# A change to a kernel

A Trainium2 kernel in raw Bass for eight cores. Each change is traced through the code before it is run; then its result is given, and at the end why.

## The inputs

From the reference program:

~~~python
D_MODEL = 1024
BATCH = 8
SEQ = 2048
DEPTH = 1
N_HEADS = 8
HEAD_DIM = 128
ATTN_WIDTH = N_HEADS * HEAD_DIM
CONV_WIDTH = D_MODEL
CONV_K = 3
MOBA_BLOCK = 256
MOBA_TOPK = 3
QUERY_CHUNK = 64
D_FF = 2816
LN_EPS = 1e-5
ALPHA = (2.0 * DEPTH) ** 0.25
BETA = (8.0 * DEPTH) ** -0.25
SPLITS = (ATTN_WIDTH, 2 * ATTN_WIDTH, 3 * ATTN_WIDTH,
          3 * ATTN_WIDTH + CONV_WIDTH, 3 * ATTN_WIDTH + 2 * CONV_WIDTH,
          3 * ATTN_WIDTH + 3 * CONV_WIDTH)
PROJ_COLS = 3 * ATTN_WIDTH + 3 * CONV_WIDTH + 2 * D_MODEL
def setup_inputs(seed: int = 0) -> dict:
    key = jax.random.key(seed)
    ks = jax.random.split(key, 20)
    nrm = jax.random.normal
    L = DEPTH
    x = nrm(ks[0], (BATCH, SEQ, D_MODEL), jnp.float32)
    ffn1_w_up = nrm(ks[1], (L, D_MODEL, 2 * D_FF), jnp.float32) * D_MODEL ** -0.5
    ffn1_w_down = nrm(ks[2], (L, D_FF, D_MODEL), jnp.float32) * (D_FF ** -0.5 * BETA)
    ln1_g = 1.0 + 0.02 * nrm(ks[3], (L, D_MODEL), jnp.float32)
    ln1_b = 0.02 * nrm(ks[4], (L, D_MODEL), jnp.float32)
    col_scale = jnp.ones((PROJ_COLS,), jnp.float32).at[2 * ATTN_WIDTH:3 * ATTN_WIDTH].set(BETA)
    w_in = nrm(ks[5], (L, D_MODEL, PROJ_COLS), jnp.float32) * D_MODEL ** -0.5 * col_scale
    b_gate = 0.1 * nrm(ks[6], (L, 2 * D_MODEL), jnp.float32)
    conv_w = nrm(ks[7], (L, CONV_K, CONV_WIDTH), jnp.float32) * CONV_K ** -0.5
    conv_b = 0.02 * nrm(ks[8], (L, CONV_WIDTH), jnp.float32)
    w_proj_attn = nrm(ks[9], (L, ATTN_WIDTH, D_MODEL), jnp.float32) * ATTN_WIDTH ** -0.5
    w_proj_conv = nrm(ks[10], (L, CONV_WIDTH, D_MODEL), jnp.float32) * CONV_WIDTH ** -0.5
    w_out = nrm(ks[11], (L, D_MODEL, D_MODEL), jnp.float32) * (D_MODEL ** -0.5 * BETA)
    ln2_g = 1.0 + 0.02 * nrm(ks[12], (L, D_MODEL), jnp.float32)
    ln2_b = 0.02 * nrm(ks[13], (L, D_MODEL), jnp.float32)
    ffn2_w_up = nrm(ks[14], (L, D_MODEL, 2 * D_FF), jnp.float32) * D_MODEL ** -0.5
    ffn2_w_down = nrm(ks[15], (L, D_FF, D_MODEL), jnp.float32) * (D_FF ** -0.5 * BETA)
    ln3_g = 1.0 + 0.02 * nrm(ks[16], (L, D_MODEL), jnp.float32)
    ln3_b = 0.02 * nrm(ks[17], (L, D_MODEL), jnp.float32)
    return {"x": x, "ffn1_w_up": ffn1_w_up, "ffn1_w_down": ffn1_w_down,
            "ln1_g": ln1_g, "ln1_b": ln1_b, "w_in": w_in, "b_gate": b_gate,
            "conv_w": conv_w, "conv_b": conv_b, "w_proj_attn": w_proj_attn,
            "w_proj_conv": w_proj_conv, "w_out": w_out, "ln2_g": ln2_g, "ln2_b": ln2_b,
            "ffn2_w_up": ffn2_w_up, "ffn2_w_down": ffn2_w_down,
            "ln3_g": ln3_g, "ln3_b": ln3_b}
~~~

## The kernel

This version passes the check below. Parts that the changes do not touch are left out, as marked.

~~~python
from contextlib import ExitStack
import numpy as np
import concourse.bass as bass
import concourse.mybir as mybir
from concourse.bass_utils import run_bass_kernel_spmd
F32 = mybir.dt.float32
BF16 = mybir.dt.bfloat16
ALU = mybir.AluOpType
AF = mybir.ActivationFunctionType
AX = mybir.AxisListType
D = 1024
S = 2048
T = 512
NT = S // T
DFF = 2816
NJ = DFF // 128
NH = 8
ALPHA = 2.0 ** 0.25
LN_EPS = 1e-5
EPS_S = LN_EPS / (ALPHA * ALPHA)
C_FFN = 0.5 / ALPHA
C_MIX = 1.0 / ALPHA
# ... lines 23 to 40 left out
    kind = unit[0]
    if kind == "U":
        _, t, w, j, u = unit
        b0 = (2 * j + u) * 8
        return "U%d" % w, range(b0, b0 + 8)
    if kind == "D":
        _, t, w, n = unit
        return "D%d" % w, range(n * 22, n * 22 + 22)
    if kind in ("K", "Q", "W"):
# ... lines 50 to 53 left out
        _, t, c, p = unit
        return "C", range((3 * c + p) * 8, (3 * c + p) * 8 + 8)
    if kind in ("GA", "PP"):
# ... lines 57 to 63 left out
def pack_weights(inp):
# ... lines 65 to 68 left out
    def group(stage, b0, W, col0, nk):
        for k in range(nk):
            put(stage, b0 + k, W[k * 128:(k + 1) * 128, col0:col0 + 128])
# ... lines 72 to 87 left out
    for c in range(8):
# ... lines 89 to 91 left out
        for u in range(2):
            group("GP", 8 * GP_POS["GA", c, u], w_in, 6144 + 1024 * u + c * 128, 8)
            W = inp["w_proj_attn" if u == 0 else "w_proj_conv"][0]
# ... lines 95 to 103 left out
    return np.ascontiguousarray(np.concatenate(parts, axis=1))
NV = 96
V_LN = [(0, 8), (16, 24), (32, 40)]
V_BG = 48
V_CW = (64, 72, 80)
V_CB = 88
NCST = 256 + 64
def pack_cst():
# ... lines 112 to 116 left out
    pb = np.zeros((2, 4, 8), np.float32)
    for ti in range(2):
        for sub in range(4):
            blk = 2 * (ti + 2) + sub // 2
            pb[ti, sub, blk] = -NEG
# ... lines 122 to 129 stand in the diff
    return 4 * t + s + 1
def row_pieces(t, s):
# ... lines 132 to 145 stand in the diff
def turns_of(t, s):
    n = row_chunks(t, s)
    return [range(c, min(c + 8, n)) for c in range(0, n, 8)]
# ... lines 149 to 158 stand in the diff
    for i in sorted(pieces):
        out += pieces[i]
    return out
HELD = 4
def mixed(convs, ups):
    out = []
    convs, ups = list(convs), list(ups)
    step = max(1, len(ups) // max(1, len(convs)))
# ... lines 167 to 182 left out
def stage_rows(t):
    rows = rows_of(t)
    fill = fill_of(t)
    weight = [22 if u[0] == "D" else 0 if u[0][0] == "L" else 8 for u in fill]
    total = sum(weight)
# ... lines 188 to 227 stand in the diff
        if t >= 2:
# ... lines 229 to 234 stand in the diff
        gp = [(k, t, c, u) for (k, c, u) in GP_ORDER]
        tail = []
        for x in last:
            tail += x + [gp.pop(0)]
        if t < 3:
            gp = with_norm(gp, t + 1, 0, 0, 2)
        out += tail + gp
# ... lines 242 to 248 stand in the diff
PANEL_NO = {}
PANEL_END = {}
# ... lines 251 to 258 left out
class Signals:
# ... lines 260 to 264 left out
    def sig(self, name, *key):
        self.count[name] += 1
        self.values[(name,) + key] = self.count[name]
        return self.handle[name], 1
# ... lines 269 to 272 left out
    def at(self, name, *key):
        if self.known is None:
# ... lines 275 to 281 stand in the diff
def build_program(table):
    nc = bass.Bass("TRN2", target_bir_lowering=False)
    xT = nc.dram_tensor("xT", [D, S], F32, kind="ExternalInput").ap()
    wpk = nc.dram_tensor("wpk", [PANELS * 128 * 2048], F32, kind="ExternalInput").ap()
    vecd = nc.dram_tensor("vec", [128, NV], F32, kind="ExternalInput").ap()
# ... lines 287 to 291 left out
    with ExitStack() as es:
        def sb(name, shape, dt):
            return es.enter_context(nc.sbuf_tensor(name, shape, dt))
# ... lines 295 to 301 stand in the diff
        qa = sb("qa", [128, NH, T], BF16)
# ... lines 303 to 309 stand in the diff
        ub = [sb("ub%d" % i, [128, T + 2], F32) for i in range(2)]
        sh = sb("sh", [128, T], F32)
        sa = sb("sa", [128, T], F32)
        uhalo = sb("uhalo", [128, 8, 2], F32)
        vec = sb("vecs", [128, NV], F32)
        hb = sb("hb", [128, 16], F32)
        past = sb("past", [128, 2, 4, 8], F32)
        identb = sb("identb", [128, 128], BF16)
# ... lines 318 to 323 left out
        ksum = sb("ksum", [128, NH, 8], F32)
        kmT = sb("kmT", [128, NH, 8], BF16)
        bm = [sb("bm%d" % i, [128, 8], F32) for i in range(2)]
# ... lines 327 to 339 stand in the diff
            base = xf3 if t == 3 and li > 0 else xf
            return base[:, c * T:(c + 1) * T]
        def back(t, c):
            return xf3[:, c * T:(c + 1) * T] if t == 3 else hF[:, 8 + 2 * c:10 + 2 * c, :].rearrange("p a s -> p (a s)").bitcast(F32)
# ... lines 344 to 347 left out
        def merged(t, c):
            return hF[:, c, :] if t < 3 else xb[0][:, c, :]
# ... lines 350 to 354 left out
        bank_of = {}
        freed_by = {}
        def take_bank(key, b, *freed):
            before = freed_by.get(b, ())
            freed_by[b] = freed
            bank_of[key] = b
            return b, before
# ... lines 362 to 368 stand in the diff
                return take_bank(key, b, *freed)
            def open_bank(before):
                for f in before:
                    e.wait_ge(*at(*f))
            here = {"panel": -1}
            def weight(unit, i):
                blk = blocks_of(unit)[1][i]
# ... lines 376 to 380 left out
            def group(unit, b, rhs, first=None):
                _, blocks = blocks_of(unit)
                last = len(blocks) - 1
                for i in range(len(blocks)):
                    gi, w, c0 = weight(unit, i)
                    if first:
                        first(i)
                    ins = e.matmul(pbk[b][:, :], lhsT=w[:, c0:c0 + 128], rhs=rhs(i), start=(i == 0), stop=(i == last))
                    if i == last:
                        ins.then_inc(*sig("mm", *unit))
                    if PANEL_END[gi] == (unit, i):
                        if i < last:
                            ins.then_inc(*sig("mm", "panel", gi))
                            panel_freed[gi] = ("mm", "panel", gi)
                        else:
                            panel_freed[gi] = ("mm",) + unit
            def up(t, w, j, u):
                unit = ("U", t, w, j, u)
# ... lines 399 to 405 stand in the diff
                if j == 0 and u == 0:
                    if w == 1 and t == 0:
                        def first(k):
                            if k % 2 == 0:
                                e.wait_ge(*at("xbq%d" % (k // 2)))
                    elif w == 1:
                        e.wait_ge(*at("xbl%d" % t))
                    else:
                        def first(k):
                            e.wait_ge(*at("xbn", t, 1, k))
                group(unit, b, lambda k: xb[t % 2][:, k, :], first)
            def down(t, w, n):
# ... lines 418 to 426 stand in the diff
                    b, before = any_bank(("LM", t, li, m), ("lnd", t, li, "mean" if m == 0 else "var"))
                    open_bank(before)
                    e.wait_ge(*at("acc", t, li, 7, m))
                    e.matmul(pbk[b][:, :], lhsT=onesf[:], rhs=a, start=True, stop=True).then_inc(*sig("mm", "LM", t, li, m))
            def keys(t, h):
                unit = ("K", t, h)
                b, before = any_bank(unit, ("kt", t, h), ("ks", t, h))
                open_bank(before)
                def first(k):
                    if h == 0:
                        e.wait_ge(*at("xbn", t, 0, k))
# ... lines 438 to 457 left out
            def gate_scores(t):
# ... lines 459 to 463 left out
                for sub in range(4):
                    for h in range(NH):
                        j = sub * 8 + h
                        ins = e.matmul(pbk[b][:, j * 8:(j + 1) * 8], lhsT=qa[:, h, sub * 128:(sub + 1) * 128],
                                       rhs=kmT[:, h, :], start=True, stop=True)
                ins.then_inc(*sig("mm", "GS", t))
            def scores(t, h, s, half):
                if (h, s, half) == (0, 0, 0):
                    e.wait_ge(*at("qv", t, NH - 1))
                    e.wait_ge(*at("kt", t, NH - 1))
                    if t == 0:
# ... lines 475 to 489 stand in the diff
                    else:
                        e.matmul(pbk[b][:, 0:n], lhsT=q, rhs=kt(h)[:, k0:k0 + n], start=True, stop=False, skip_group_check=True)
                        e.matmul(pbk[b][:, n - 128:n], lhsT=identb[:], rhs=trineg[:], start=False, stop=True,
                                 skip_group_check=True).then_inc(*sig("mm", *key))
            def turn(t, h, s, half):
                chunks = turns_of(t, s)[half]
# ... lines 496 to 525 stand in the diff
                open_bank(before)
                group(unit, b, lambda k: xb[t % 2][:, k, :])
            def gate(t, c, u):
                unit = ("GA", t, c, u)
                b, before = any_bank(unit, ("sga", t, c, u))
                open_bank(before)
                group(unit, b, lambda k: xb[t % 2][:, k, :])
            def project(t, c, u):
# ... lines 534 to 549 stand in the diff
                if kind == "U":
                    up(*x[1:])
                elif kind == "D":
# ... lines 553 to 559 left out
                elif kind == "V":
                    values(*x[1:])
# ... lines 562 to 581 stand in the diff
                    gate(*x[1:])
                elif kind == "PP":
# ... lines 584 to 587 left out
        def _(e):
# ... lines 589 to 592 left out
            def up_gate(t, w, j):
                i = j % 3
                e.wait_ge(*at("mm", "U", t, w, j, 0))
# ... lines 596 to 602 stand in the diff
            def square(kind, t, w, n):
                _, li = stat_after((kind, t, w))
# ... lines 605 to 609 left out
            def norm_scale(t, li):
                _, a2 = accs(t, li)
                e.wait_ge(*at("lnd", t, li, "var"))
                e.activation(out=a2, in_=a2, func=AF.Ln, bias=epst[:, 0:1], scale=1.0).then_inc(*sig("rstd", t, li, 0))
                e.wait_ge(*at("rstd", t, li, 0))
                e.activation(out=a2, in_=a2, func=AF.Exp, scale=-0.5).then_inc(*sig("rstd", t, li, 1))
            def norm_out(t, li, c):
# ... lines 617 to 625 stand in the diff
            def keys(t, h):
                e.wait_ge(*at("mm", "K", t, h))
# ... lines 628 to 635 stand in the diff
                e.wait_ge(*at("bias", t, h, s))
# ... lines 637 to 657 stand in the diff
                    e.wait_ge(*at("mm", "C", t, c, 0))
                    wait_free("sh")
                    free["sh"] = ("ub", t, c)
                    e.copy(out=sh[:], in_=pbk[bank_of["C", t, c, 0]][:, :]).then_inc(*sig("cvh", t, c))
                elif p == 1:
                    wait_free(("ub", c % 2))
# ... lines 664 to 686 left out
            for x in PLAN:
# ... lines 688 to 690 left out
                elif kind == "D":
                    square("D", x[1], x[2], x[3])
                elif kind == "W":
# ... lines 694 to 701 stand in the diff
                    values(*x[1:3])
                elif kind == "EX":
                    exps(*x[1:])
# ... lines 705 to 711 stand in the diff
                    gate(*x[1:])
        @block.vector
        def _(e):
# ... lines 715 to 729 stand in the diff
                    return
                e.wait_ge(*at("sq", t, li, n))
                if n == 1:
                    e.tensor_tensor(out=a2, in0=sq(0)[:], in1=sq(1)[:], op=ALU.add).then_inc(*sig("acc", t, li, 1, 1))
# ... lines 734 to 736 left out
            def resid(kind, t, w, n):
                _, li = stat_after((kind, t, w))
                a1, _ = accs(t, li)
                x = old = xfc(t, li, n)
                if kind == "W":
                    key, coef = ("W", t, n), 0.5 * C_MIX
                    old = back(t, n)
                    e.wait_ge(*at("mm", *key))
                    e.wait_ge(*at("rl%d" % n, t))
# ... lines 746 to 752 stand in the diff
                                       op1=ALU.add).then_inc(*sig("resid", kind, t, w, n))
                e.wait_ge(*at("resid", kind, t, w, n))
                if n == 1:
                    e.tensor_tensor(out=a1, in0=xfc(t, li, 0), in1=x, op=ALU.add).then_inc(*sig("acc", t, li, 1, 0))
# ... lines 757 to 767 left out
                e.tensor_scalar(out=a1, in0=pbk[bank_of["LM", t, li, 0]][:, :], scalar1=1.0 / D, scalar2=None,
                                op0=ALU.mult).then_inc(*sig("lnd", t, li, "mean"))
# ... lines 770 to 773 left out
                e.scalar_tensor_tensor(out=a2, in0=pbk[bank_of["LM", t, li, 1]][:, :], scalar=1.0 / D, in1=a2,
                                       op0=ALU.mult, op1=ALU.subtract).then_inc(*sig("lnd", t, li, "var"))
# ... lines 776 to 785 left out
                e.tensor_tensor(out=x, in0=x, in1=a2, op=ALU.mult).then_inc(*sig("xhat", t, li, c, 0))
                e.wait_ge(*at("xhat", t, li, c, 0))
                e.tensor_tensor(out=x, in0=x, in1=a1, op=ALU.add).then_inc(*sig("xhat", t, li, c, 1))
            def keys(t, h):
                e.wait_ge(*at("kt", t, h))
                e.tensor_reduce(out=ksum[:, h, 2 * t:2 * t + 2],
                                in_=pbk[bank_of["K", t, h]][:, :].rearrange("p (a b) -> p a b", a=2),
                                axis=AX.X, op=ALU.add).then_inc(*sig("ks", t, h))
            def key_means(t):
                e.wait_ge(*at("ks", t, NH - 1))
                if t == 0:
                    e.wait_ge(*at("setup", "km"))
                e.tensor_scalar(out=kmT[:, :, 2 * t:2 * t + 2], in0=ksum[:, :, 2 * t:2 * t + 2], scalar1=1.0 / 256.0,
                                scalar2=None, op0=ALU.mult).then_inc(*sig("km", t))
            def queries(t, h):
                e.wait_ge(*at("mm", "Q", t, h))
                e.tensor_scalar(out=qa[:, h, :], in0=pbk[bank_of["Q", t, h]][:, :], scalar1=SCALE, scalar2=None,
# ... lines 803 to 810 stand in the diff
                    e.wait_ge(*at("pastl"))
                e.tensor_tensor(out=Gm[:].rearrange("p (a h b) -> p a h b", h=8, b=8),
                                in0=pbk[bank_of["GS", t]][:, 0:256].rearrange("p (a h b) -> p a h b", h=8, b=8),
                                in1=past[:, t - 2, :, :].unsqueeze(2).to_broadcast([128, 4, 8, 8]),
                                op=ALU.add).then_inc(*sig("gsel", t, "Gm"))
                e.wait_ge(*at("gsel", t, "Gm"))
                for j in range(32):
                    e.max(out=top8[:, j, :], in_=Gm[:, j * 8:(j + 1) * 8]).then_inc(*sig("gsel", t, "top", j))
                e.wait_ge(*at("gsel", t, "top", 31))
                e.tensor_tensor(out=blkb[:], in0=Gm[:].rearrange("p (a b) -> p a b", b=8),
                                in1=top8[:, :, 3:4].to_broadcast([128, 32, 8]), op=ALU.is_ge).then_inc(*sig("gsel", t, "sel"))
                e.wait_ge(*at("gsel", t, "sel"))
# ... lines 823 to 866 stand in the diff
                                negate=True).then_inc(*sig("negm", t, h, s, 1))
# ... lines 868 to 892 stand in the diff
                    e.wait_ge(*at("mm", "C", t, c, 1))
                    e.wait_ge(*at("cvh", t, c))
# ... lines 895 to 918 left out
                    e.tensor_tensor(out=merged(t, c), in0=tb[(2 * c) % 4][:], in1=g[:], op=ALU.add).then_inc(*sig("mrg", t, c))
            e.wait_ge(*at("vecl"))
            e.tensor_scalar(out=hb[:], in0=vec[:, V_BG:V_BG + 16], scalar1=0.5, scalar2=None, op0=ALU.mult).then_inc(*sig("cons", "hb"))
            for x in PLAN:
# ... lines 923 to 942 left out
                    values(*x[1:3])
                elif kind == "GS":
# ... lines 945 to 952 stand in the diff
                    conv(*x[1:])
                elif kind == "PP":
                    project(*x[1:])
        @block.gpsimd
        def _(e):
# ... lines 958 to 965 left out
            def load_xb(t):
                if t >= 2:
                    e.wait_ge(*at("mm", "U", t - 2, 2, NJ - 1, 1))
                e.dma_start(out=xb[t % 2][:], in_=xTv[:, :, t * T:(t + 1) * T]).then_inc(*landed("xbl%d" % t))
            for q in range(4):
                if q == 0:
                    feed(0)
                e.dma_start(out=xb[0][:, 2 * q:2 * q + 2, :], in_=xTv[:, 2 * q:2 * q + 2, 0:T]).then_inc(*landed("xbq%d" % q))
            e.memset(onesf[:], 1.0).then_inc(*sig("setup", "ones"))
# ... lines 975 to 980 stand in the diff
            e.dma_start(out=trineg[:], in_=cstd[:, 128:256]).then_inc(*landed("tril"))
            for gi in range(NSLOT, len(PANEL_FEED)):
# ... lines 983 to 1033 left out
    _, table = build_program(None)
# ... lines 1035 to 1040 left out
    B = x.shape[0]
    wp = pack_weights(inputs)
    vec = pack_vec(inputs)
# ... lines 1044 to 1053 left out
~~~

## The check

Each version is built for the chip and then run in the instruction-level simulator with its race detector on. The run must end, and the outputs must be finite and agree with the reference within bounds. A version can fail by a data race, a semaphore race, a deadlock, NaN or inf, wrong values, a read of memory that it has not written, or a refusal by the build. The simulator fills memory that was never written with NaN and refuses most reads of bytes that still belong to an earlier tile.

## Change 1, to the kernel above

~~~diff
--- before.py
+++ after.py
@@ -122,8 +122,8 @@
             pb[ti, sub, blk + 1:] = NEG
     c[:, 256:320] = pb.reshape(1, 64)
     return c
-def tanh_form(t, w):
-    return (t, w) not in ((0, 1), (3, 2))
+def tanh_form(t, w, j):
+    return (t, w) not in ((0, 1), (3, 2)) and ((t, w) != (1, 1) or j >= 8)
 def rows_of(t):
     return [(h, s) for h in range(NH) for s in range(4)]
 def row_chunks(t, s):
@@ -132,14 +132,12 @@
     n = 128 * row_chunks(t, s)
     return [(k, min(512, n - k)) for k in range(0, n, 512)]
 def row_exps(t, s):
-    out = []
-    for p, (k0, n) in enumerate(row_pieces(t, s)):
-        if t < 2:
-            out.append((p, k0, n, 0))
-        else:
-            for k in range(k0, k0 + n, 256):
-                out.append((p, k, min(256, k0 + n - k), k // 256))
-    return out
+    n = 128 * row_chunks(t, s)
+    if t < 2:
+        return [(0, n, 0, 0)]
+    return [(k, min(256, n - k), k // 256, 0 if k < 1024 else 1) for k in range(0, n, 256)]
+def exp_of(t, s, p):
+    return max(i for i, (k, n, _, _) in enumerate(row_exps(t, s)) if k < 512 * p + 512)
 def score_halves(t, s):
     n = len(row_pieces(t, s))
     return range(0, min(2, n)), range(2, n)
@@ -149,10 +147,12 @@
 def stage_ffn(t, w):
     out = [("U", t, w, j, u) for j in range(NJ) for u in range(2)]
     return out + [("D", t, w, n) for n in range(8)]
-def with_norm(units, t, li, at, step):
+def with_norm(units, t, li, at, step, rows=True):
     pieces = {at: [("LM", t, li)], at + 1: [("LR", t, li)]}
     for c in range(8):
         pieces.setdefault(at + 2 + c * step, []).append(("LX", t, li, c))
+        if rows:
+            pieces[at + 2 + c * step].append(("LF", t, li, c))
     out = []
     for i, x in enumerate(units):
         out += pieces.pop(i, []) + [x]
@@ -188,40 +188,34 @@
     done = 0
     out = []
     def turned(p, half):
+        if half and len(turns_of(t, p[2])) == 1:
+            return []
         return [("T",) + p + (half,), (("TD",) if half == 0 else ("TA",)) + p]
     def product(p):
-        return [("PV", t, p[1], p[2] // 2), ("AO", t, p[1], p[2] // 2)] if p[2] % 2 == 1 else []
-    p = None
-    pending = []
+        return [("PV",) + p, ("DV",) + p]
+    def back(p):
+        return [("OT",) + p] + ([("AO", t, p[1], p[2] // 2)] if p[2] % 2 == 1 else [])
+    p = pp = None
     for r, (h, s) in enumerate(rows):
         mine = []
         while fill and (done < total * (r + 1) / len(rows) or fill[0][0][0] == "L"):
             done += weight.pop(0)
             mine.append(fill.pop(0))
         row = (t, h, s)
-        two = len(row_pieces(t, s)) > 2
         k = max(1, (len(mine) + 1) // 3)
         A, B, C = mine[:k], mine[k:2 * k], mine[2 * k:]
-        out += [("S",) + row + (0,), ("S",) + row + (1,), ("RM",) + row + (0,)]
-        if p:
-            out += [("SC",) + p]
-        out += [("RM",) + row + (1,)]
-        out += A + pending + [("EX",) + row + (0,)]
-        pending = []
-        if p:
-            out += turned(p, 0)
-        out += B + [("EX",) + row + (1,)]
-        if p and len(turns_of(t, p[2])) > 1:
-            out += turned(p, 1)
+        out += [("S",) + row + (0,), ("S",) + row + (1,), ("RM",) + row + (0,), ("RM",) + row + (1,)]
+        out += A + (product(pp) if pp else []) + [("EX",) + row + (0,)]
+        out += turned(p, 0) if p else []
+        out += B + (back(pp) if pp else []) + [("EX",) + row + (1,)]
+        out += turned(p, 1) if p else []
         out += C
-        if p:
-            pending = product(p)
-        p = row
-    last = [[("SC",) + p] + pending, turned(p, 0), turned(p, 1) if len(turns_of(t, p[2])) > 1 else [], product(p)]
+        pp, p = p, row
+    last = [product(pp) + turned(p, 0), back(pp) + turned(p, 1), product(p), back(p)]
     return out + fill, last
 def plan():
     out = stage_ffn(0, 1)
-    out += with_norm([("U", 1, 1, j, u) for j in range(8) for u in range(2)], 0, 0, 3, 1)
+    out += with_norm([("U", 1, 1, j, u) for j in range(8) for u in range(2)], 0, 0, 3, 1, False)
     for t in range(NT):
         kqv = [("K", t, h) for h in range(NH)] + [("Q", t, h) for h in range(NH)]
         kqv += [("V", t, i, sp) for i in range(4) for sp in range(2)]
@@ -229,6 +223,9 @@
             kqv.append(("GS", t))
         if t > 0:
             kqv = with_norm(kqv, t - 1, 1, 3, 2)
+        else:
+            for c in range(8):
+                kqv.insert(9 + 2 * c, ("LF", 0, 0, c))
         out += kqv
         rows, last = stage_rows(t)
         out += [("X", t)] + rows + [("X", None)]
@@ -242,7 +239,7 @@
         out += [("W", t, n) for n in range(8)]
     out += with_norm([("D", 2, 2, n) for n in range(8 - HELD, 8)], 3, 1, 1, 0)
     out += with_norm([x for x in stage_ffn(3, 2)], 2, 2, 4, 2)
-    out += [("LM", 3, 2), ("LR", 3, 2)] + [("LX", 3, 2, c) for c in range(8)]
+    out += [("LM", 3, 2), ("LR", 3, 2)] + [(k, 3, 2, c) for c in range(8) for k in ("LX", "LF")]
     return out
 PLAN = plan()
 PANEL_FEED = []
@@ -275,7 +272,7 @@
             return self.handle[name], 1
         return self.handle[name], self.known[(name,) + key]
 SIGNALS = ["mm", "silu", "gh", "hid", "resid", "sq", "acc", "lnd", "rstd", "xhat", "xbn", "xfn", "kt", "ks", "km", "qv",
-           "vva", "vvd", "gsel", "bmax", "negm", "bias", "expp", "psc", "ta", "td", "ao", "cvh", "halo_in", "ub",
+           "vva", "vvd", "gsel", "bmax", "negm", "bias", "expp", "ta", "td", "rec", "dv", "ao", "cvh", "halo_in", "ub",
            "halo_out", "tapa", "tap", "co", "sga", "gy", "mrg", "setup", "cons", "xfl", "vecl", "identl", "tril", "pastl"] + \
           ["xbl%d" % t for t in range(1, NT)] + ["xbq%d" % q for q in range(4)] + ["slot%d" % i for i in range(NSLOT)] + \
           ["spw%d" % c for c in range(8)] + ["rl%d" % c for c in range(8)] + ["st%d" % c for c in range(8)]
@@ -295,7 +292,7 @@
         G = Signals(nc, es, SIGNALS, table)
         sig, at, landed = G.sig, G.at, G.landed
         KT = sb("KT", [128, NH * S], BF16)
-        VV = sb("VV", [128, S // 128, D], BF16)
+        VV = sb("VV", [128, S // 128, NH, 130], BF16)
         xf = sb("xf", [128, 8 * T], F32)
         xb = [sb("xb%d" % i, [128, 8, T], BF16) for i in range(2)]
         hF = sb("hF", [128, 24, T], BF16)
@@ -303,7 +300,8 @@
         co = sb("co", [128, 8, T], BF16)
         ring = [sb("ring%d" % i, [128, 2048], BF16) for i in range(NSLOT)]
         P = [sb("P%d" % i, [128, S], BF16) for i in range(2)]
-        PT = sb("PT", [128, 16, 256], BF16)
+        PT = [sb("PT%d" % i, [128, 16, 128], BF16) for i in range(2)]
+        ob = [sb("ob%d" % i, [128, 128], BF16) for i in range(2)]
         acc1 = sb("acc1", [128, T], F32)
         acc2 = sb("acc2", [128, T], F32)
         tb = [sb("tb%d" % i, [128, T], F32) for i in range(4)]
@@ -327,13 +325,18 @@
         bmk = [sb("bmk%d" % i, [128, 8], F32) for i in range(2)]
         negm = [sb("negm%d" % i, [128, 1], F32) for i in range(2)]
         bias = [sb("bias%d" % i, [128, 8], F32) for i in range(2)]
-        den = [sb("den%d" % i, [128, 8], F32) for i in range(2)]
-        dsum = [sb("dsum%d" % i, [128, 2], F32) for i in range(2)]
-        pbk = [es.enter_context(nc.psum_tensor("pb%d" % i, [128, T], F32)) for i in range(8)]
+        rden = [sb("rden%d" % i, [128, 1], F32) for i in range(2)]
+        scr = es.enter_context(nc.psum_tensor("scr", [128, 4 * T], F32))
+        pbk = [scr[:, i * T:(i + 1) * T] for i in range(4)] + [es.enter_context(nc.psum_tensor("pb%d" % i, [128, T], F32)) for i in range(4, 8)]
         block = es.enter_context(nc.Block())
         xf3 = KT[:, 0:8 * T * 2].bitcast(F32)
         late = KT[:, 8 * T * 2:8 * T * 4].bitcast(F32)
         pturn = pbk[4][:, :].bitcast(BF16)
+        pback = pbk[5][:, 384:512].bitcast(BF16)
+        prod = pbk[5][:, 0:129]
+        def scores_at(t, h, s, k0, n):
+            o = T * ((4 * h + s) % 2) if t == 0 else 0
+            return scr[:, o + k0:o + k0 + n]
         def kt(h):
             return KT[:, h * S:(h + 1) * S]
         def xfc(t, li, c):
@@ -362,7 +365,7 @@
         panel_freed = {}
         @block.tensor
         def _(e):
-            banks = {"n": 0, "all": list(range(8)), "scores": 0, "of_scores": [0, 1, 2, 3]}
+            banks = {"n": 0, "all": [0, 1, 2, 3, 6, 7]}
             def any_bank(key, *freed):
                 b = banks["all"][banks["n"] % len(banks["all"])]
                 banks["n"] += 1
@@ -399,7 +402,7 @@
                 if u == 1:
                     freed = ("hid", t, w, j)
                 else:
-                    freed = ("gh", t, w, j) if tanh_form(t, w) else ("silu", t, w, j)
+                    freed = ("gh", t, w, j) if tanh_form(t, w, j) else ("silu", t, w, j)
                 b, before = any_bank(unit, freed)
                 open_bank(before)
                 first = None
@@ -418,9 +421,12 @@
                 unit = ("D", t, w, n)
                 b, before = any_bank(unit, ("resid", "D", t, w, n))
                 open_bank(before)
+                def first(k):
+                    if n == 0 and k >= NJ - 3:
+                        e.wait_ge(*at("hid", t, w, k))
                 if n == 0:
-                    e.wait_ge(*at("hid", t, w, NJ - 1))
-                group(unit, b, lambda k: hF[:, k, :])
+                    e.wait_ge(*at("hid", t, w, NJ - 4))
+                group(unit, b, lambda k: hF[:, k, :], first)
             def norm_sums(t, li):
                 a1, a2 = accs(t, li)
                 for m, a in enumerate((a1, a2)):
@@ -475,15 +481,11 @@
                         e.wait_ge(*at("identl"))
                         e.wait_ge(*at("tril"))
                 pieces = row_pieces(t, s)
-                exps = row_exps(t, s)
                 q = qa[:, h, s * 128:(s + 1) * 128]
                 for p in score_halves(t, s)[half]:
                     k0, n = pieces[p]
-                    done_with = max(x for x, (o, _, _, _) in enumerate(exps) if o == p)
                     key = ("S", t, h, s, p)
-                    ring_of = banks["of_scores"]
-                    b, before = take_bank(key, ring_of[banks["scores"] % len(ring_of)], ("expp", t, h, s, done_with))
-                    banks["scores"] += 1
+                    b, before = take_bank(key, (4 * h + s) % 2 if t == 0 else p, ("expp", t, h, s, exp_of(t, s, p)))
                     open_bank(before)
                     if p < len(pieces) - 1:
                         e.matmul(pbk[b][:, 0:n], lhsT=q, rhs=kt(h)[:, k0:k0 + n], start=True, stop=True).then_inc(*sig("mm", *key))
@@ -496,30 +498,33 @@
                 key = ("T", t, h, s, half)
                 b, before = take_bank(key, 4, ("td", t, h, s) if half == 0 else ("ta", t, h, s))
                 open_bank(before)
-                if half == 0:
-                    e.wait_ge(*at("psc", t, h, s))
+                e.wait_ge(*at("expp", t, h, s, max(i for i, x in enumerate(row_exps(t, s)) if x[3] == half or t < 2)))
                 p = P[(4 * h + s) % 2]
                 ins = None
                 for i, c in enumerate(chunks):
                     ins = e.transpose(pturn[:, i * 128:(i + 1) * 128], p[:, c * 128:(c + 1) * 128], identb[:])
                 ins.then_inc(*sig("mm", *key))
-            def weighted(t, h, j):
-                key = ("PV", t, h, j)
-                b, before = take_bank(key, 5, ("ao", t, h, j))
-                open_bank(before)
-                if h == 0 and j == 0:
+            def weighted(t, h, s):
+                r = 4 * h + s
+                if (t, r) == (0, 0):
+                    e.wait_ge(*at("setup", "vones"))
+                if r == 0:
                     e.wait_ge(*at("vva", t, 3))
                     e.wait_ge(*at("vvd", t, 3))
-                for s in (2 * j, 2 * j + 1):
-                    e.wait_ge(*at("td", t, h, s))
-                    if len(turns_of(t, s)) > 1:
-                        e.wait_ge(*at("ta", t, h, s))
-                n = row_chunks(t, 2 * j + 1)
+                if r > 0 and s % 2 == 0:
+                    ph, ps = rows_of(t)[r - 1]
+                    e.wait_ge(*at("ao", t, ph, ps // 2))
+                e.wait_ge(*at("td", t, h, s))
+                if len(turns_of(t, s)) > 1:
+                    e.wait_ge(*at("ta", t, h, s))
+                n = row_chunks(t, s)
                 for c in range(n):
-                    q0 = 128 if c == n - 1 else 0
-                    ins = e.matmul(pbk[b][:, q0:256], lhsT=VV[:, c, h * 128:(h + 1) * 128], rhs=PT[:, c, q0:256],
-                                   start=(c == 0), stop=(c == n - 1), skip_group_check=True)
-                ins.then_inc(*sig("mm", *key))
+                    ins = e.matmul(prod, lhsT=PT[r % 2][:, c, :], rhs=VV[:, c, h, 0:129], start=(c == 0), stop=(c == n - 1),
+                                   skip_group_check=True)
+                ins.then_inc(*sig("mm", "PV", t, h, s))
+            def turn_back(t, h, s):
+                e.wait_ge(*at("dv", t, h, s))
+                e.transpose(pback[:, (s % 2) * 128:(s % 2) * 128 + 128], ob[s % 2][:], identb[:]).then_inc(*sig("mm", "OT", t, h, s))
             def conv(t, c, p):
                 unit = ("C", t, c, p)
                 b, before = any_bank(unit, (("cvh", t, c), ("ub", t, c), ("co", t, c))[p])
@@ -534,16 +539,18 @@
                 unit = ("PP", t, c, u)
                 b, before = any_bank(unit, ("gy", t, c, u))
                 open_bank(before)
-                if c == 0:
-                    e.wait_ge(*(at("ao", t, NH - 1, 1) if u == 0 else at("co", t, 7)))
-                group(unit, b, lambda k: (qa if u == 0 else co)[:, k, :])
+                def first(k):
+                    if c == 0:
+                        e.wait_ge(*(at("ao", t, k, 1) if u == 0 else at("co", t, k)))
+                group(unit, b, lambda k: (qa if u == 0 else co)[:, k, :], first)
             def out_proj(t, n):
                 unit = ("W", t, n)
                 b, before = any_bank(unit, ("resid", "W", t, 0, n))
                 open_bank(before)
-                if n == 0:
-                    e.wait_ge(*at("mrg", t, 7))
-                group(unit, b, lambda k: merged(t, k))
+                def first(k):
+                    if n == 0:
+                        e.wait_ge(*at("mrg", t, k))
+                group(unit, b, lambda k: merged(t, k), first)
             e.wait_ge(*at("setup", "ones"))
             for x in PLAN:
                 kind = x[0]
@@ -562,20 +569,15 @@
                 elif kind == "GS":
                     gate_scores(*x[1:])
                 elif kind == "X":
-                    if x[1] is None:
-                        banks["all"] = [0, 1, 2, 3, 6, 7]
-                    elif x[1] < 2:
-                        banks["all"], banks["of_scores"] = [2, 3, 6, 7], [0, 1]
-                    elif x[1] == 2:
-                        banks["all"], banks["of_scores"] = [3, 6, 7], [0, 1, 2]
-                    else:
-                        banks["all"], banks["of_scores"] = [6, 7], [0, 1, 2, 3]
+                    banks["all"] = {None: [0, 1, 2, 3, 6, 7], 0: [2, 3, 6, 7], 1: [2, 3, 6, 7], 2: [3, 6, 7], 3: [6, 7]}[x[1]]
                 elif kind == "S":
                     scores(*x[1:])
                 elif kind == "T":
                     turn(*x[1:])
                 elif kind == "PV":
                     weighted(*x[1:])
+                elif kind == "OT":
+                    turn_back(*x[1:])
                 elif kind == "C":
                     conv(*x[1:])
                 elif kind == "GA":
@@ -596,7 +598,7 @@
                 wait_free(("tb", i))
                 free["tb", i] = ("hid", t, w, j)
                 pb = pbk[bank_of["U", t, w, j, 0]]
-                if tanh_form(t, w):
+                if tanh_form(t, w, j):
                     e.activation(out=tb[i][:], in_=pb[:, :], func=AF.Tanh, scale=0.5).then_inc(*sig("silu", t, w, j))
                 else:
                     e.activation(out=tb[i][:], in_=pb[:, :], func=AF.Silu).then_inc(*sig("silu", t, w, j))
@@ -617,9 +619,13 @@
                 g0, b0 = V_LN[li]
                 x = xfc(t, li, c)
                 e.wait_ge(*at("xhat", t, li, c, 1))
+                e.activation(out=xb[t % 2][:, c, :], in_=x, func=AF.Identity, bias=vec[:, b0 + c:b0 + c + 1],
+                             scale=vec[:, g0 + c:g0 + c + 1]).then_inc(*sig("xbn", t, li, c))
+            def norm_rows(t, li, c):
+                g0, b0 = V_LN[li]
+                x = xfc(t, li, c)
+                e.wait_ge(*at("xhat", t, li, c, 1))
                 if li < 2:
-                    e.activation(out=xb[t % 2][:, c, :], in_=x, func=AF.Identity, bias=vec[:, b0 + c:b0 + c + 1],
-                                 scale=vec[:, g0 + c:g0 + c + 1]).then_inc(*sig("xbn", t, li, c))
                     e.wait_ge(*at("xbn", t, li, c))
                 e.activation(out=x, in_=x, func=AF.Identity, bias=vec[:, b0 + c:b0 + c + 1],
                              scale=vec[:, g0 + c:g0 + c + 1]).then_inc(*sig("xfn", t, li, c))
@@ -628,8 +634,8 @@
                 e.copy(out=kt(h)[:, t * T:(t + 1) * T], in_=pbk[bank_of["K", t, h]][:, :]).then_inc(*sig("kt", t, h))
             def values(t, i):
                 e.wait_ge(*at("mm", "V", t, i, 0))
-                e.copy(out=VV[:, 4 * t:4 * t + 2, i * 256:(i + 1) * 256],
-                       in_=pbk[bank_of["V", t, i, 0]][:, :].rearrange("p (a b) -> p a b", a=2)).then_inc(*sig("vva", t, i))
+                e.copy(out=VV[:, 4 * t:4 * t + 2, 2 * i:2 * i + 2, 0:128],
+                       in_=pbk[bank_of["V", t, i, 0]][:, :].rearrange("p (a h b) -> p a h b", a=2, h=2)).then_inc(*sig("vva", t, i))
             def exps(t, h, s, half):
                 r = 4 * h + s
                 rows = rows_of(t)
@@ -637,21 +643,18 @@
                 if r >= 2 and half == 0:
                     ph, ps = rows[r - 2]
                     e.wait_ge(*at("mm", "T", t, ph, ps, len(turns_of(t, ps)) - 1))
-                for i, (p, k0, n, blk) in enumerate(row_exps(t, s)):
-                    if p not in score_halves(t, s)[half]:
-                        continue
-                    c0 = k0 % 512
-                    b = negm[r % 2][:, 0:1] if t < 2 else bias[r % 2][:, blk:blk + 1]
-                    e.activation(out=P[r % 2][:, k0:k0 + n], in_=pbk[bank_of["S", t, h, s, p]][:, c0:c0 + n], func=AF.Exp,
-                                 bias=b, scale=1.0, accum_out=den[r % 2][:, i:i + 1]).then_inc(*sig("expp", t, h, s, i))
+                for i, (k0, n, blk, part) in enumerate(row_exps(t, s)):
+                    if part == half:
+                        b = negm[r % 2][:, 0:1] if t < 2 else bias[r % 2][:, blk:blk + 1]
+                        e.activation(out=P[r % 2][:, k0:k0 + n], in_=scores_at(t, h, s, k0, n), func=AF.Exp, bias=b,
+                                     scale=1.0).then_inc(*sig("expp", t, h, s, i))
             def turn(t, h, s):
                 n = len(turns_of(t, s)[1])
                 e.wait_ge(*at("mm", "T", t, h, s, 1))
-                e.copy(out=PT[:, 8:8 + n, (s % 2) * 128:(s % 2) * 128 + 128],
-                       in_=pturn[:, 0:n * 128].rearrange("p (c q) -> p c q", q=128)).then_inc(*sig("ta", t, h, s))
-            def weighted(t, h, j):
-                e.wait_ge(*at("mm", "PV", t, h, j))
-                e.copy(out=qa[:, h, j * 256:(j + 1) * 256], in_=pbk[5][:, 0:256]).then_inc(*sig("ao", t, h, j))
+                e.copy(out=PT[s % 2][:, 8:8 + n, :], in_=pturn[:, 0:n * 128].rearrange("p (c q) -> p c q", q=128)).then_inc(*sig("ta", t, h, s))
+            def turned_back(t, h, j):
+                e.wait_ge(*at("mm", "OT", t, h, 2 * j + 1))
+                e.copy(out=qa[:, h, j * 256:(j + 1) * 256], in_=pback[:, :]).then_inc(*sig("ao", t, h, j))
             def conv(t, c, p):
                 u = ub[c % 2]
                 if p == 0:
@@ -694,8 +697,10 @@
                     square("W", x[1], 0, x[2])
                 elif kind == "LM":
                     norm_scale(*x[1:])
-                elif kind == "LX":
+                elif kind == "LX" and x[2] < 2:
                     norm_out(*x[1:])
+                elif kind == "LF":
+                    norm_rows(*x[1:])
                 elif kind == "K":
                     keys(*x[1:])
                 elif kind == "V" and x[3] == 0:
@@ -705,7 +710,7 @@
                 elif kind == "TA":
                     turn(*x[1:])
                 elif kind == "AO":
-                    weighted(*x[1:])
+                    turned_back(*x[1:])
                 elif kind == "C":
                     conv(*x[1:])
                 elif kind == "GA":
@@ -715,15 +720,19 @@
             def up(t, w, j, u):
                 i = j % 3
                 if u == 0:
-                    if tanh_form(t, w):
+                    if tanh_form(t, w, j):
                         e.wait_ge(*at("silu", t, w, j))
                         e.scalar_tensor_tensor(out=tb[i][:], in0=tb[i][:], scalar=1.0, in1=pbk[bank_of["U", t, w, j, 0]][:, :],
                                                op0=ALU.add, op1=ALU.mult).then_inc(*sig("gh", t, w, j))
                 else:
                     e.wait_ge(*at("mm", "U", t, w, j, 1))
-                    e.wait_ge(*(at("gh", t, w, j) if tanh_form(t, w) else at("silu", t, w, j)))
-                    e.tensor_tensor(out=hF[:, j, :], in0=tb[i][:], in1=pbk[bank_of["U", t, w, j, 1]][:, :],
-                                    op=ALU.mult).then_inc(*sig("hid", t, w, j))
+                    e.wait_ge(*(at("gh", t, w, j) if tanh_form(t, w, j) else at("silu", t, w, j)))
+                    if tanh_form(t, w, NJ - 1) and not tanh_form(t, w, j):
+                        e.scalar_tensor_tensor(out=hF[:, j, :], in0=tb[i][:], scalar=2.0, in1=pbk[bank_of["U", t, w, j, 1]][:, :],
+                                               op0=ALU.mult, op1=ALU.mult).then_inc(*sig("hid", t, w, j))
+                    else:
+                        e.tensor_tensor(out=hF[:, j, :], in0=tb[i][:], in1=pbk[bank_of["U", t, w, j, 1]][:, :],
+                                        op=ALU.mult).then_inc(*sig("hid", t, w, j))
             def add_square(t, li, n):
                 _, a2 = accs(t, li)
                 if n == 0:
@@ -746,7 +755,7 @@
                     if t < 3:
                         e.wait_ge(*at("spw%d" % n, t + 1))
                 else:
-                    key, coef = ("D", t, w, n), (0.5 * C_FFN if tanh_form(t, w) else C_FFN)
+                    key, coef = ("D", t, w, n), (0.5 * C_FFN if tanh_form(t, w, NJ - 1) else C_FFN)
                     e.wait_ge(*at("mm", *key))
                     e.wait_ge(*(at("xfl", t) if w == 1 else at("xfn", t, 1, n)))
                 e.scalar_tensor_tensor(out=x, in0=pbk[bank_of[key]][:, :], scalar=coef, in1=old, op0=ALU.mult,
@@ -803,8 +812,8 @@
                                 op0=ALU.mult).then_inc(*sig("qv", t, h))
             def values(t, i):
                 e.wait_ge(*at("mm", "V", t, i, 1))
-                e.tensor_copy(out=VV[:, 4 * t + 2:4 * t + 4, i * 256:(i + 1) * 256],
-                              in_=pbk[bank_of["V", t, i, 1]][:, :].rearrange("p (a b) -> p a b", a=2)).then_inc(*sig("vvd", t, i))
+                e.tensor_copy(out=VV[:, 4 * t + 2:4 * t + 4, 2 * i:2 * i + 2, 0:128],
+                              in_=pbk[bank_of["V", t, i, 1]][:, :].rearrange("p (a h b) -> p a h b", a=2, h=2)).then_inc(*sig("vvd", t, i))
             def select(t):
                 e.wait_ge(*at("mm", "GS", t))
                 if t == 2:
@@ -823,44 +832,33 @@
                 e.tensor_scalar(out=blkb[:], in0=blkb[:], scalar1=-1.0, scalar2=-NEG, op0=ALU.add,
                                 op1=ALU.mult).then_inc(*sig("gsel", t, "bias"))
             def row_max(t, h, s, half):
-                i = (4 * h + s) % 2
-                pieces = row_pieces(t, s)
-                todo = score_halves(t, s)[half]
+                i = s % 2
+                last = len(row_pieces(t, s)) - 1
+                keys = 128 * row_chunks(t, s)
                 if t < 2:
-                    n = len(pieces)
-                    for p in todo:
-                        k0, w = pieces[p]
-                        e.wait_ge(*at("mm", "S", t, h, s, p))
-                        pb = pbk[bank_of["S", t, h, s, p]]
-                        if n == 1:
-                            e.tensor_reduce(out=negm[i][:, 0:1], in_=pb[:, 0:w], axis=AX.X, op=ALU.max,
-                                            negate=True).then_inc(*sig("bias", t, h, s))
-                        else:
-                            e.tensor_reduce(out=bm[i][:, p:p + 1], in_=pb[:, 0:w], axis=AX.X,
-                                            op=ALU.max).then_inc(*sig("bmax", t, h, s, p))
-                    if n > 1 and half == 0:
-                        e.wait_ge(*at("bmax", t, h, s, n - 1))
-                        e.tensor_reduce(out=negm[i][:, 0:1], in_=bm[i][:, 0:n], axis=AX.X, op=ALU.max,
+                    if half == 0:
+                        e.wait_ge(*at("mm", "S", t, h, s, last))
+                        e.tensor_reduce(out=negm[i][:, 0:1], in_=scores_at(t, h, s, 0, keys), axis=AX.X, op=ALU.max,
                                         negate=True).then_inc(*sig("bias", t, h, s))
                     return
                 nb = len(row_exps(t, s))
-                for p in todo:
-                    k0, w = pieces[p]
-                    e.wait_ge(*at("mm", "S", t, h, s, p))
-                    pb = pbk[bank_of["S", t, h, s, p]]
-                    b0, full = k0 // 256, w // 256
-                    if full:
-                        e.tensor_reduce(out=bm[i][:, b0:b0 + full], in_=pb[:, 0:full * 256].rearrange("p (a b) -> p a b", b=256),
-                                        axis=AX.X, op=ALU.max).then_inc(*sig("bmax", t, h, s, b0 + full - 1))
-                    if w % 256:
-                        e.tensor_reduce(out=bm[i][:, b0 + full:b0 + full + 1], in_=pb[:, full * 256:w],
-                                        axis=AX.X, op=ALU.max).then_inc(*sig("bmax", t, h, s, b0 + full))
                 if half == 0:
+                    e.wait_ge(*at("mm", "S", t, h, s, 1))
+                    e.tensor_reduce(out=bm[i][:, 0:4], in_=scores_at(t, h, s, 0, 1024).rearrange("p (a b) -> p a b", b=256),
+                                    axis=AX.X, op=ALU.max).then_inc(*sig("bmax", t, h, s, 0))
                     return
+                e.wait_ge(*at("mm", "S", t, h, s, last))
+                full = (keys - 1024) // 256
+                if full:
+                    e.tensor_reduce(out=bm[i][:, 4:4 + full], in_=scores_at(t, h, s, 1024, 256 * full).rearrange("p (a b) -> p a b", b=256),
+                                    axis=AX.X, op=ALU.max).then_inc(*sig("bmax", t, h, s, 1))
+                if keys % 256:
+                    e.tensor_reduce(out=bm[i][:, nb - 1:nb], in_=scores_at(t, h, s, keys - 128, 128),
+                                    axis=AX.X, op=ALU.max).then_inc(*sig("bmax", t, h, s, 2))
                 if (h, s) == (0, 0):
                     e.wait_ge(*at("gsel", t, "bias"))
                 sel = blkb[:, s * 8 + h, 0:nb]
-                e.wait_ge(*at("bmax", t, h, s, nb - 1))
+                e.wait_ge(*at("bmax", t, h, s, 2 if keys % 256 else 1))
                 e.tensor_tensor(out=bmk[i][:, 0:nb], in0=bm[i][:, 0:nb], in1=sel, op=ALU.add).then_inc(*sig("negm", t, h, s, 0))
                 e.wait_ge(*at("negm", t, h, s, 0))
                 e.tensor_reduce(out=negm[i][:, 0:1], in_=bmk[i][:, 0:nb], axis=AX.X, op=ALU.max,
@@ -868,25 +866,16 @@
                 e.wait_ge(*at("negm", t, h, s, 1))
                 e.tensor_scalar(out=bias[i][:, 0:nb], in0=sel, scalar1=negm[i][:, 0:1], scalar2=None,
                                 op0=ALU.add).then_inc(*sig("bias", t, h, s))
-            def row_scale(t, h, s):
-                i = (4 * h + s) % 2
-                n = len(row_exps(t, s))
-                e.wait_ge(*at("expp", t, h, s, n - 1))
-                total = den[i][:, 0:1]
-                if n > 1:
-                    e.tensor_reduce(out=dsum[i][:, 0:1], in_=den[i][:, 0:n], axis=AX.X, op=ALU.add).then_inc(*sig("psc", t, h, s, "sum"))
-                    e.wait_ge(*at("psc", t, h, s, "sum"))
-                    total = dsum[i][:, 0:1]
-                e.reciprocal(out=dsum[i][:, 1:2], in_=total).then_inc(*sig("psc", t, h, s, "rec"))
-                e.wait_ge(*at("psc", t, h, s, "rec"))
-                w = 128 * row_chunks(t, s)
-                e.tensor_scalar(out=P[i][:, 0:w], in0=P[i][:, 0:w], scalar1=dsum[i][:, 1:2], scalar2=None,
-                                op0=ALU.mult).then_inc(*sig("psc", t, h, s))
             def turn(t, h, s):
                 n = len(turns_of(t, s)[0])
                 e.wait_ge(*at("mm", "T", t, h, s, 0))
-                e.tensor_copy(out=PT[:, 0:n, (s % 2) * 128:(s % 2) * 128 + 128],
-                              in_=pturn[:, 0:n * 128].rearrange("p (c q) -> p c q", q=128)).then_inc(*sig("td", t, h, s))
+                e.tensor_copy(out=PT[s % 2][:, 0:n, :], in_=pturn[:, 0:n * 128].rearrange("p (c q) -> p c q", q=128)).then_inc(*sig("td", t, h, s))
+            def divide(t, h, s):
+                e.wait_ge(*at("mm", "PV", t, h, s))
+                e.reciprocal(out=rden[s % 2][:], in_=prod[:, 128:129]).then_inc(*sig("rec", t, h, s))
+                e.wait_ge(*at("rec", t, h, s))
+                e.tensor_scalar(out=ob[s % 2][:], in0=prod[:, 0:128], scalar1=rden[s % 2][:, 0:1], scalar2=None,
+                                op0=ALU.mult).then_inc(*sig("dv", t, h, s))
             def conv(t, c, p):
                 u = ub[c % 2]
                 if p == 1:
@@ -945,8 +934,8 @@
                     select(*x[1:])
                 elif kind == "RM":
                     row_max(*x[1:])
-                elif kind == "SC":
-                    row_scale(*x[1:])
+                elif kind == "DV":
+                    divide(*x[1:])
                 elif kind == "TD":
                     turn(*x[1:])
                 elif kind == "C":
@@ -975,6 +964,7 @@
             e.memset(epst[:], EPS_S).then_inc(*sig("setup", "eps"))
             e.memset(uhalo[:], 0.0).then_inc(*sig("setup", "halo"))
             e.memset(kmT[:], 0.0).then_inc(*sig("setup", "km"))
+            e.memset(VV[:, :, :, 128:130], 1.0).then_inc(*sig("setup", "vones"))
             for gi in range(1, NSLOT):
                 feed(gi)
             e.dma_start(out=identb[:], in_=cstd[:, 0:128]).then_inc(*landed("identl"))
~~~

### Trace

1. The hunks in order.
- `tanh_form` gains `j`; tile 1, w 1, j below 8 goes to Silu.
- `row_exps` gives one piece for t<2, otherwise 256-wide pieces with a part flag; `exp_of` is new.
- `with_norm` emits `LF`; the row plan gets `PV`/`DV`/`OT`/`AO` and loses `SC`.
- `SIGNALS` loses `psc`, gains `rec`, `dv`.
- `VV` becomes [128,16,8,130]; `PT` becomes two tiles; `ob` and `rden` are new; `den` and `dsum` go.
- `scr` covers four PSUM banks; bank 5 holds `prod` (fp32 columns 0..128) and `pback` (columns 384..511 as bf16).
- `any_bank` starts with six banks; scores take fixed banks.
- `down`, `project` and `out_proj` wait per k.
- `norm_out` is split; `row_max` is rewritten; `divide` is new; a memset of ones is added.

2. Silu and scale. The tanh form gives (tanh(g/2)+1)·g = 2·silu(g). For (1,1), j<8, the hid write is `scalar=2.0 ... op0=ALU.mult, op1=ALU.mult`, again 2·silu·u, and the residual coefficient uses `tanh_form(t, w, NJ - 1)`, which is 0.5·C_FFN. The two agree. For (0,1) and (3,2) both tests are false, so the plain product and C_FFN stay. The bank is freed by `silu`, its only reader in that form.

3. Space. SBUF tensors, all named except six small ones: KT 32768, VV 33280, xf 16384, xb 16384, hF 24576, qa and co 16384, P 8192, PT 8192, ob 512, acc 4096, tb 8192 make 168960. Then ub 4112, sh and sa 4096, uhalo/vec/hb/past/identb 1024, the small left-out ones about 3844 (inferred from their uses), ksum to rden 592: about 182628. Against about 212,800 that leaves about 30,200; before it was about 31,100. NSLOT is not printed, but each slot takes 4096, and both remainders admit seven slots and no more. So a ring that fit before still fits, barring padding. PSUM is 4+4 banks, exactly eight.

4. Scores, t=0. Row r uses bank r%2, and `scores_at` has offset 512·(r%2) with at most 512 columns. For t=1 there are 5 to 8 chunks: pieces in banks 0 and 1, one Exp over up to 1024 columns. Spanning banks in one instruction is a read the Trainium skill allows (Advanced Engine Details, the read-write bubble workarounds). Both banks are freed by `expp` 0, since `exp_of` gives 0. For t=2, three banks; t=3, four. The lists `[2,3,6,7]`, `[3,6,7]`, `[6,7]` avoid them.

5. `exp_of` at t=3, s=0 (13 chunks, 1664 keys): entries at k=0,256,...,1536, seven in all. p=0 gives 1, p=1 gives 3, p=2 gives 5, p=3 gives 6. Each bank is released by its last reader. Could PE write bank 0 while ACT still reads bank 1? Yes, but those are different banks.

6. `row_max`. t=2, s=0: 1152 keys, full=0, remainder writes `bm[4:5]`, nb=5, wait on `bmax` 2. s=1: 1280, full=1, `bm[4:5]`, wait on 1. s=3: 1536, full=2, `bm[4:6]`, nb=6. t=3, s=0: full=2, plus `bm[6:7]`. No column of `bm[0:nb]` is unwritten. The early signals (`bmax` 0) are covered because DVE completes in order on one counter. Overwriting `negm[i]` or `bias[i]` while Exp of row r-2 reads: S(r) waited for a later or equal `expp`, and DVE waited for S(r).

7. Transposes. T half 0 for t≥2 waits for the last entry with part 0, index 3, which covers chunks 0..7; half 1 waits for the last entry. For t<2 a row has at most 8 chunks, so one turn; `turned` returns nothing for half 1. P is now unscaled and only ACT writes it; `exps` waits for T of row r-2 before overwriting.

8. `PT`. Does TD of row r overwrite `PT[r%2]` under PV(r-2)? In iteration r+1 the T of row r is issued; PV(r-2) was issued in iteration r. The tensor engine page says matmuls complete in program order, so `mm T` implies PV(r-2) is done.

9. Bank 5, the riskiest place. PE order is PV(pp), OT(pp), PV(next). DVE reads `prod` after `mm PV`; OT waits `dv`, so no PE write meets the read. ACT reads `pback` after OT of the odd row; the next PV has s even and waits `ao` of the previous row. For odd s the previous row has no AO, and its OT already waited `dv`. At a new tile, r=0 has no `ao` wait, but `project` with c=0 waited `at("ao", t, 7, 1)` on PE before.

10. Written bits in bank 5. PV of the odd row has `start=(c == 0)`, which clears bits of the whole bank while `pback` half 0 holds the even row's output. The PSUM page says only bits are cleared, and the bytes stay readable. PV's chain is not interrupted by another bank-5 write: its loop is contiguous. Each transpose writes 128 bf16 at an even offset, so pairs are aligned words.

11. The denominators. `prod` is [q,129] from `VV[:, c, h, 0:129]`; column 128 sums P because `VV[:, :, :, 128:130]` is memset to 1.0. PE waits `("setup","vones")` before the first PV. ACT and DVE write only 0:128, viewed as (a h b), matching heads 2i, 2i+1. `divide` waits `rec` before using `rden`; PSUM input, SBUF scalar and output are legal for VectorE. `ob[s%2]` is rewritten after `mm PV(pp)`, which follows OT(pp-2).

12. Normal paths. `LF` waits `xbn` for li<2 before the in-place write. For t=0, `rows=False` drops it from the norm and `kqv.insert(9 + 2 * c, ...)` puts it before the rows, where D(1,1) sits. The spill and load waits are in unseen lines; the wait before each row is spilled must name `xfn`, which still exists.

13. Deadlock. In iteration r: S(r) needs EX(r-1); PV(r-2) needs TD and TA of r-2 (iteration r-1) and AO(r-3) (iteration r-1); EX(r,0) needs T(r-2), also iteration r-1. Every dependency precedes in PLAN. In `last`, three units of `gp` come before the final AO, the same count as before. `GP_ORDER` is not printed.

14. Per-k waits. `down` waits hid 18, then 19, 20, 21 inside; `project` waits `ao` k and `co` k; `out_proj` waits `mrg` k. Each is a counter of one in-order engine, so the bytes read at k are present.

15. Weighing: no printed line leaves an access unordered or a value wrong. The riskiest access is bank 5 shared by PE, DVE and ACT, closed by `e.wait_ge(*at("dv", t, h, s))` and the `ao` wait in `weighted`. What remains is unseen: aliases of `PT`, the panel filter over the new kinds, and the spill order after the delayed `LF`. The forecast is a pass.

Verdict before the run: it passes the check (chance of passing: 80 in 100).

### Result

The version passed the check.

## Why change 1 passed

A near version failed with a data race:

~~~text
PsumBankConflict: PSUM bank conflict (core 0): Activation READ(pb5) and the earlier PE WRITE(pb5) both use PSUM bank 5, partitions 0-31, and nothing orders them: the earlier instruction is PE instruction #1026 and engine Activation is only synchronized with PE instructions through #1005.
Prior Instruction I-1285 :  PE Matmult out=[dt.float32@pb5_set:[[512, 128], [1, 129]]] in=[dt.bfloat16@VV_set+2080:[[16640, 128], [1, 129]], dt.bfloat16@PT0_set+256:[[2048, 128], [1, 128]]] start_tensor_calc=False stop_tensor_calc=True tile_size=(128, 128) tile_position=(0, 0)  update:S[mm]++1
[cut]
~~~

From that version to this one (the hunks that bear on the fault; 4 others are left out):

~~~diff
--- before.py
+++ after.py
@@ -514,6 +512,7 @@
                     e.wait_ge(*at("vva", t, 3))
                     e.wait_ge(*at("vvd", t, 3))
-                if r >= 2:
-                    e.wait_ge(*at("dv", t, *rows_of(t)[r - 2]))
+                if r > 0 and s % 2 == 0:
+                    ph, ps = rows_of(t)[r - 1]
+                    e.wait_ge(*at("ao", t, ph, ps // 2))
                 e.wait_ge(*at("td", t, h, s))
                 if len(turns_of(t, s)) > 1:
@@ -521,12 +520,9 @@
                 n = row_chunks(t, s)
                 for c in range(n):
-                    ins = e.matmul(prod(h, s), lhsT=PT[r % 2][:, c, :], rhs=VV[:, c, h, 0:129], start=(c == 0), stop=(c == n - 1),
+                    ins = e.matmul(prod, lhsT=PT[r % 2][:, c, :], rhs=VV[:, c, h, 0:129], start=(c == 0), stop=(c == n - 1),
                                    skip_group_check=True)
                 ins.then_inc(*sig("mm", "PV", t, h, s))
             def turn_back(t, h, s):
                 e.wait_ge(*at("dv", t, h, s))
-                if s % 2 == 0 and (h, s) != (0, 0):
-                    ph, ps = rows_of(t)[4 * h + s - 1]
-                    e.wait_ge(*at("ao", t, ph, ps // 2))
                 e.transpose(pback[:, (s % 2) * 128:(s % 2) * 128 + 128], ob[s % 2][:], identb[:]).then_inc(*sig("mm", "OT", t, h, s))
             def conv(t, c, p):
~~~

The change put `prod` and `pback` in one PSUM bank: PE writes both, VectorE reads `prod`, ScalarE reads `pback`. The weakest point is the next even row's PV, which PE could write while ScalarE still copies `pback[:, :]` for the pair before. The line that stops it is in `weighted`: `if r > 0 and s % 2 == 0:` followed by `e.wait_ge(*at("ao", t, ph, ps // 2))`.

The near version lacked it there. Of bank 5's readers, its PV itself waited in tile 0 only for VectorE, through `dv` of row r-2, and the `ao` wait stood in `turn_back`, which PE issues after that PV. The message names the pair: an Activation read of pb5 against a PE Matmult, the last of its chain, reading `VV_set+2080` and `PT0_set+256`. In elements those are chunk 2 of head 0 (2·1040 and 2·128), so it is PV of tile 0, row (0, 2). The read is likely AO of (0, 0), ordered with PE only through #1005, likely OT of row (0, 1).

The rule comes from the message and from the PSUM page: ScalarE and TensorE may not use one bank and quadrant together, even in disjoint columns. VectorE's reads are safe because OT waits for `dv` before PE goes on to the next PV. At a new tile, `project` has already waited for the last `ao`.

The trace in hindsight. Step 9 decided it: it placed the risk in bank 5 and stated the even-row `ao` wait that the near version lacks in `weighted`.

Step 13 is false for tile 0: "S(r) needs EX(r-1)". There row r takes bank r%2, so S(r) waits for EX(r-2), a looser wait; the no-cycle finding stands.

Rested on unseen lines: step 3, six small tensors and the slot count; step 12, where D(1,1) sits and the spill waits; step 14, which engine raises `co`. The pass shows that the build accepted the space and that no race, deadlock or out-of-bound value was found on this run. It does not settle the chip, which was not run.

To carry over. When a change packs two results into one PSUM bank, check that every later write to that bank, disjoint columns included, waits for the other engine's last read before the write itself and not at a later instruction.
